# A change to a kernel

A Trainium2 kernel in Tile. Each change is traced through the code before it is run; then its result is given, and at the end why.

## The inputs

From the reference program:

~~~python
D_MODEL = 1024
BATCH = 1
SEQ = 1024
DEPTH = 1
GRID_W = 64
CTX_LEN = 256
MLSTM_HEADS = 4
MLSTM_DH = 128
MLSTM_W = MLSTM_HEADS * MLSTM_DH
MLSTM_CHUNK = 64
QK_CONV = 3
N_GATES = 4 * MLSTM_HEADS
ATTN_HEADS = 8
KV_HEADS = 2
ATTN_DH = 64
ATTN_W = ATTN_HEADS * ATTN_DH
KV_W = KV_HEADS * ATTN_DH
GQA_GROUP = ATTN_HEADS // KV_HEADS
WINDOW = 128
ATTN_BLOCK = 128
ROPE_BASE = 10000.0
ROPE_AXIS_PAIRS = ATTN_DH // 4
MIX_W = MLSTM_W + ATTN_W
IN_SPLITS = (2 * MLSTM_W, 3 * MLSTM_W, 4 * MLSTM_W, 4 * MLSTM_W + N_GATES,
             4 * MLSTM_W + N_GATES + ATTN_W, 4 * MLSTM_W + N_GATES + ATTN_W + KV_W)
IN_COLS = 4 * MLSTM_W + N_GATES + ATTN_W + 2 * KV_W
D_FF = 2816
FFN_CONV = 3
EPS = 1e-6
kernel_name = 'hymba_mlstm_swa_convglu_dit'
_drawn_inputs = setup_inputs
def setup_inputs(seed: int = 0) -> dict:
    key = jax.random.key(seed)
    ks = jax.random.split(key, 20)
    nrm = lambda k, shape, s: jax.random.normal(k, shape, jnp.float32) * s
    f_bias = jnp.linspace(3.0, 6.0, MLSTM_HEADS, dtype=jnp.float32)
    zero_h = jnp.zeros((MLSTM_HEADS,), jnp.float32)
    gate_base = jnp.stack([zero_h, f_bias, zero_h, f_bias]).reshape(-1)
    return {
        'x': nrm(ks[0], (BATCH, SEQ, D_MODEL), 1.0),
        'c': nrm(ks[1], (BATCH, D_MODEL), 1.0),
        'ctx': nrm(ks[2], (BATCH, CTX_LEN, D_MODEL), 1.0),
        'c_ctx': nrm(ks[3], (D_MODEL,), 1.0),
        'w_ada': nrm(ks[4], (DEPTH, D_MODEL, 6 * D_MODEL), 0.5 * D_MODEL ** -0.5),
        'b_ada': nrm(ks[5], (DEPTH, 6 * D_MODEL), 0.02),
        'norm_mix': 1.0 + nrm(ks[6], (DEPTH, D_MODEL), 0.02),
        'norm_ffn': 1.0 + nrm(ks[7], (DEPTH, D_MODEL), 0.02),
        'w_in': nrm(ks[8], (DEPTH, D_MODEL, IN_COLS), D_MODEL ** -0.5),
        'gate_b': gate_base[None, :] + nrm(ks[9], (DEPTH, N_GATES), 0.1),
        'qk_conv_w': nrm(ks[10], (DEPTH, QK_CONV, 2 * MLSTM_W), QK_CONV ** -0.5),
        'qk_conv_b': nrm(ks[11], (DEPTH, 2 * MLSTM_W), 0.02),
        'mlstm_norm': 1.0 + nrm(ks[12], (DEPTH, MLSTM_W), 0.02),
        'attn_sink': nrm(ks[13], (DEPTH, ATTN_HEADS), 0.5),
        'w_out': nrm(ks[14], (DEPTH, MIX_W, D_MODEL), MIX_W ** -0.5),
        'w_up': nrm(ks[15], (DEPTH, D_MODEL, 2 * D_FF), D_MODEL ** -0.5),
        'ffn_conv_w': nrm(ks[16], (DEPTH, FFN_CONV, D_FF), FFN_CONV ** -0.5),
        'ffn_conv_b': nrm(ks[17], (DEPTH, D_FF), 0.02),
        'w_down': nrm(ks[18], (DEPTH, D_FF, D_MODEL), D_FF ** -0.5),
        'final_norm': 1.0 + nrm(ks[19], (D_MODEL,), 0.02),
    }
def setup_inputs(seed=0):
    import zlib
    import numpy as np
    out = dict(_drawn_inputs(seed))
    spreads = {}
    factors = {'ctx': 3.172,
     'norm_mix': 8.0,
     'norm_ffn': 8.0,
     'qk_conv_b': 173.944,
     'mlstm_norm': 32.398,
     'attn_sink': 8.0,
     'ffn_conv_b': 23.414,
     'final_norm': 22.655}
    for name, (base, spread) in spreads.items():
        noise = np.random.default_rng([zlib.crc32(name.encode()), seed]).standard_normal(out[name].shape)
        drawn = base * np.exp(spread * noise) if base else spread * noise
        out[name] = jnp.asarray(drawn.astype(out[name].dtype))
    for name, factor in factors.items():
        out[name] = (out[name] * factor).astype(out[name].dtype)
    return out
~~~

## The kernel

This version passes the check below. Parts that the changes do not touch are left out, as marked.

~~~python
from contextlib import ExitStack
import numpy as np
import concourse.bass as bass
import concourse.tile as tile
from concourse import mybir
F32 = mybir.dt.float32
F32R = mybir.dt.float32r
BF16 = mybir.dt.bfloat16
AF = mybir.ActivationFunctionType
ALU = mybir.AluOpType
AX = mybir.AxisListType
PSUM = bass.MemoryType.PSUM
DRAM = bass.MemoryType.DRAM
P = 128
D = 1024
KT = D // P
SEQ = 1024
CTX = 256
NL = SEQ // P
NC = CTX // P
NCH = NL + NC
H = 4
DH = 128
AH = 8
KVH = 2
ADH = 64
FF = 2816
NF = FF // P
KD = NF // 2
EPS = 1e-6
BIG = 1e30
XW = 272
PB = 6
RATE = 1.4
RATE3 = 0.37
QB = 2
GC = (-1, 1, 3, 5)
NA = 1
LAG = 2
LW3 = 12
FN = 7
TN = 5
SA = 2
LW = 5
WBS = (4, 4, 5, 6)
HB = 5
XB = 6
# ... lines 48 to 54 stand in the diff
               ("qkc", 32), ("ffc", 4 * NF)):
    SP[_n] = (_o, _o + _w)
    _o += _w
NSP = _o
RW = {}
_o = 0
for _n, _w in (("gain", 512), ("gate_b", 16), ("sink", 8), ("fnorm", 1024)):
    RW[_n] = (_o, _o + _w)
    _o += _w
NRW = _o
def build(tc, I, out, dbg=None):
    nc = tc.nc
    dbg = dbg or {}
    V, S, G, T = nc.vector, nc.scalar, nc.gpsimd, nc.tensor
    top = ExitStack()
    cp = top.enter_context(tc.tile_pool(name="cp", bufs=1))
    ident = cp.tile([P, P], F32, name="ident")
    identr = cp.tile([P, P], F32R, name="identr")
    identb = cp.tile([P, P], BF16, name="identb")
    ones = cp.tile([P, P], F32, name="ones")
    amask = cp.tile([P, 2, P], BF16, name="amask")
    nsink = cp.tile([P, AH], F32, name="nsink")
    sp = cp.tile([P, NSP], F32, name="sp")
    ada2 = cp.tile([P, 32], F32, name="ada2")
    scc = cp.tile([P, KT], F32, name="scc")
    eps_t = cp.tile([P, 1], F32, name="eps_t")
    cp.tile([P, 24], F32, name="pad")
    def spc(n, i=0, w=1):
        a = SP[n][0] + i
        return sp[:, a:a + w]
    def rwc(n, i=0, w=None):
        a, b = RW[n]
        return rw[:, a + i:(b if w is None else a + i + w)]
    nc.sync.dma_start(sp[:], I["sp"])
    nc.sync.dma_start(ident[:], I["cst"][:, 0])
    def dump(name, ap):
        if name in dbg:
            nc.sync.dma_start(dbg[name], ap)
    kvp = top.enter_context(tc.tile_pool(name="kvp", bufs=1, space=DRAM))
    kv_d = kvp.tile([NCH, P, 2 * P], F32, name="kv_d")
    q_d = kvp.tile([NL, P, AH, P], F32, name="q_d")
    row_d = kvp.tile([32, P], F32, name="row_d")
    x2_d = [kvp.tile([P, D], F32, name=f"x2_d{b}") for b in range(NL)]
    act_d = {(n, j): kvp.tile([P, 512], F32, name=f"act_{n}_{j}") for n in ("a11", "a12", "a22", "s1", "s2", "s3", "s4")
             for j in range(KD)}
    rstk = ExitStack()
    rp = rstk.enter_context(tc.tile_pool(name="rp", bufs=1, side="right"))
    ym = rp.tile([P, NL, 512], F32, name="ym")
    p1 = ExitStack()
    hps = [p1.enter_context(tc.tile_pool(name=f"hp{n}", bufs=1)) for n in range(2)]
    hl_ = lambda n: [hps[n].tile([P, KT, 512], F32R, name=f"hl{n}{i}", tag=f"hl{n}{i}") for i in range(2)]
    hl = [hl_(0)]
    cstk = ExitStack()
    sr = cstk.enter_context(tc.tile_pool(name="sr", bufs=2, side="right"))
    hcp = cstk.enter_context(tc.tile_pool(name="hcp", bufs=1, side="right"))
    hc = [hcp.tile([P, KT, CTX], F32R, name=f"hc{i}") for i in range(2)]
    def hsl(part, kt, c):
        if c < NC:
            return hc[part][:, kt, c * P:(c + 1) * P]
        c -= NC
        return hl[c // 4][part][:, kt, c % 4 * P:(c % 4 + 1) * P]
    st = p1.enter_context(tc.tile_pool(name="st", bufs=2))
    def load_split(src, w, rawf=None, split=True, alloc=True):
        room = lambda: [st.tile([P, KT, XW], F32R, name=n, tag=n)[:].rearrange("p a b -> p (a b)")[:, :KT * w]
                        .rearrange("p (k f) -> p k f", k=KT) for n in ("wh", "wl")]
        hi, lo = room() if alloc else (None, None)
        raws = {}
        def load(q):
            raws[q] = rawf() if rawf else sr.tile([P, 4, XW], F32, name="wr", tag="wr")
            nc.sync.dma_start(raws[q][:, :, :w], src[:, 4 * q:4 * q + 4, :])
        def cut(q):
            ks, raw = slice(4 * q, 4 * q + 4), raws[q]
            S.copy(hi[:, ks, :w], raw[:, :, :w])
            V.tensor_tensor(out=lo[:, ks, :w], in0=raw[:, :, :w], in1=hi[:, ks, :w].bitcast(F32), op=ALU.subtract)
        if split:
            for q in range(2):
                load(q)
                cut(q)
            return hi, lo
        for q in range(2):
            load(q)
        def rest():
# ... lines 137 to 139 left out
            for q in range(2):
                cut(q)
            return hi, lo
        return rest
    pdk, pkk, plk, pa_ = (ExitStack() for _ in range(4))
    pd = pdk.enter_context(tc.tile_pool(name="pd", bufs=2, space=PSUM, side="right"))
# ... lines 146 to 152 left out
    rope = xp.tile([P, 2, NL, ADH], F32, name="rope", bufs=1)
    p0 = ExitStack()
# ... lines 155 to 171 left out
    V.tensor_reduce(out=sel[:], in_=ident[:].rearrange("p (g v) -> p v g", g=4)[:, 0:2], axis=AX.X, op=ALU.add)
    V.tensor_copy(scc[:], sc[:].rearrange("p (k j) -> p k j", j=2)[:, :, 0])
    xis, pts = {}, {}
    def x_load(c):
        xis[c] = xin.tile([P, D], F32, name="xi", tag="xi")
        src = I["ctx"][c * P:(c + 1) * P, :] if c < NC else I["x"][(c - NC) * P:(c - NC + 1) * P, :]
        nc.sync.dma_start(xis[c][:], src)
# ... lines 179 to 184 left out
    def x_trans(c):
        xi = xis.pop(c)
# ... lines 187 to 191 left out
    def x_evac(c):
        for q, e in enumerate((S.copy, V.tensor_copy)):
            e(xT[:, 4 * q:4 * q + 4, c * P:(c + 1) * P], pts.pop((c, q))[:])
# ... lines 195 to 197 left out
    def ada_load(n, q, cut=1):
# ... lines 199 to 205 left out
        w = 4 // cut
        for i in range(cut):
# ... lines 208 to 211 left out
    def ada_mm(n, q):
# ... lines 213 to 216 left out
        pa, wa = pas[n], wps.pop((n, q))
# ... lines 218 to 234 left out
    def modulate(half, grp, ks=range(4)):
        t0, w, j, dst = ((0, 256, 1, hc), (256, 512, 0, hl[0]), (768, 512, 0, hl[-1]))[grp]
# ... lines 237 to 239 left out
        for kt in kts:
            hhs[kt] = ym[:, 3 + hn[0] % HB, :w]
            hn[0] += 1
            eng = V if kt % 4 in MV[grp] else G
            eng.tensor_scalar(out=hhs[kt], in0=xT[:, kt, t0:t0 + w], scalar1=modG[:, kt, j:j + 1],
                              scalar2=modS[:, kt, j:j + 1], op0=ALU.mult, op1=ALU.add)
        for kt in kts:
# ... lines 247 to 250 left out
    def mm3(ps, st_hi, st_lo, mv_hi, mv_lo, first, last):
        T.matmul(ps, st_hi, mv_hi, start=first, stop=False)
        T.matmul(ps, st_hi, mv_lo, start=False, stop=False)
        T.matmul(ps, st_lo, mv_hi, start=False, stop=last)
# ... lines 255 to 260 left out
        for kt in kts:
            mm3(px[:, :XW], hsl(0, kt, c), hsl(1, kt, c), wX[0][:, kt, :], wX[1][:, kt, :], kt == 0, kt == KT - 1)
    def px_out(c):
        px = pxs.pop(c)
# ... lines 265 to 268 left out
        else:
# ... lines 270 to 273 left out
            for i in range(2):
                G.tensor_tensor(out=ta[:, i].rearrange("p (h e) -> p h e", h=KVH),
# ... lines 276 to 279 left out
            G.tensor_tensor(out=kvv[:, :, 0], in0=tv[:, 0, :, 0], in1=tv[:, 1, :, 1], op=ALU.subtract)
            G.tensor_tensor(out=kvv[:, :, 1], in0=tv[:, 1, :, 0], in1=tv[:, 0, :, 1], op=ALU.add)
        nc.sync.dma_start(kv_d[c], kv[:])
    K0, K1 = range(4), range(4, 8)
    with tc.manual_schedule(engines={mybir.EngineType.PE, mybir.EngineType.DVE, mybir.EngineType.Activation,
                                     mybir.EngineType.Pool}):
        with tc.manual_schedule(engines={mybir.EngineType.SP}):
# ... lines 287 to 324 left out
            hl.append(hl_(1))
# ... lines 326 to 360 left out
    p0.close()
    mstk = ExitStack()
# ... lines 363 to 365 left out
    astk = ExitStack()
# ... lines 367 to 380 left out
    gi, gfl, gw, gd = g80("gi"), g80("gfl"), g80("gw"), g80("gd")
    mh, ml = g80("mh", F32R), g80("ml")
    mhf = mh[:].bitcast(F32)
    def gate_chain():
# ... lines 385 to 437 left out
        V.tensor_tensor(out=fl(gw), in0=fl(a_), in1=fl(me), op=ALU.subtract)
        S.activation(fl(gw), fl(gw), AF.Exp)
        V.tensor_scalar(out=fl(gw), in0=fl(gw), scalar1=float(DH) ** -0.5, scalar2=None, op0=ALU.mult)
# ... lines 441 to 443 left out
    def conv(dst, ps, w, cb):
        S.activation(dst, ps[:, :w], AF.Identity, bias=spc("qkc", cb + 3), scale=spc("qkc", cb + 1))
        V.scalar_tensor_tensor(out=dst[:, 1:w], in0=ps[:, 0:w - 1], scalar=spc("qkc", cb), in1=dst[:, 1:w],
                               op0=ALU.mult, op1=ALU.add)
        V.scalar_tensor_tensor(out=dst[:, 0:w - 1], in0=ps[:, 1:w], scalar=spc("qkc", cb + 2), in1=dst[:, 0:w - 1],
                               op0=ALU.mult, op1=ALU.add)
    def silu(dst, ps, w):
        S.activation(ps[:, :w], dst, AF.Tanh)
        V.scalar_tensor_tensor(out=dst, in0=ps[:, :w], scalar=1.0, in1=dst, op0=ALU.add, op1=ALU.mult)
# ... lines 453 to 456 left out
    def dense(h, wkq, wvo, kT, qT, va):
        def kq(which):
# ... lines 459 to 471 left out
            for kt in range(KT):
                for (sw, part) in parts:
                    for n in range(2):
                        T.matmul(pp[:, 512 * n:512 * n + 512], wkq[sw][:, kt, cs],
                                 hl[n][part][:, kt, :], start=kt == 0 and sw + part == 0, stop=kt == KT - 1 and part == 1)
# ... lines 477 to 481 left out
            later.append((dst, pp, SEQ))
        def vo(b):
# ... lines 484 to 490 left out
            marks.append(V.tensor_copy(ym[:, b, h * DH:(h + 1) * DH], pv[:, DH:2 * DH]).ins)
            while later:
                silu(*later.pop())
# ... lines 494 to 498 left out
        for kt in range(KT):
# ... lines 500 to 505 left out
        silu(*later.pop())
# ... lines 507 to 512 left out
        for b in range(1, NL):
# ... lines 514 to 521 left out
    def mlstm(h, kT, qT, va):
        cbk = tp.tile([P, NL, DH + 1], F32, name="cbk", tag="cbk", bufs=1)
        kwf = tp.tile([P, NCH - 1, DH], F32, name="kwf", tag="kwf", bufs=1)
        hid = tp.tile([P, NL, DH], F32, name="hid", tag="hid", bufs=1)
        hss = tp.tile([P, NL], F32, name="hss", tag="hss")
# ... lines 527 to 530 left out
        def tr(c):
# ... lines 532 to 534 left out
            if c != NC:
                kwb = tp.tile([P, DH], F32, name="kwb", tag="kwb", bufs=3)
                kins[0] = S.activation(kwb[:], pn[:, 0:P], AF.Copy, scale=g1(gw, 1, c)).ins
            if c < NCH - 1:
                V.tensor_scalar(out=kwf[:, c], in0=pn[:, 0:P], scalar1=g1(gw, 0, c), scalar2=None, op0=ALU.mult)
# ... lines 540 to 542 left out
        ahead.append(tr(order[1][1]))
        yield
        prev = None
        for i, c in enumerate(order[1][:-1]):
            pn, kwb = ahead.pop(0)
            if i + 2 < NCH - 1:
                ahead.append(tr(order[1][i + 2]))
            elif i + 2 == NCH - 1:
# ... lines 551 to 554 left out
            elif c == 0:
                nx = cbk[:, NL - 1]
            else:
                nx = cbk[:, c - NC - 1]
            if prev is None:
# ... lines 560 to 564 left out
            if i == FN and fins:
                with tc.issue_after(kins[0]):
                    fins.pop()()
            if i == TN:
                with tc.issue_after(kins[0]):
                    S.activation(yv, yv, AF.Tanh, scale=0.5)
                G.tensor_scalar(out=yv, in0=yv, scalar1=1.0, scalar2=1.0, op0=ALU.add, op1=ALU.mult)
                G.tensor_tensor(out=yv, in0=yv, in1=rwc("gain", h * DH, DH).unsqueeze(1).broadcast_to([P, NL, DH]),
# ... lines 573 to 575 left out
        def step(c, ps):
            T.matmul(ps, kwf[:, c], va[:, c], start=True, stop=True)
            nx = tp.tile([P, E1], F32, name="cst", tag="cst")
            if cf[0] is None:
                V.tensor_copy(nx[:], ps)
            else:
                V.scalar_tensor_tensor(out=nx[:], in0=cf[0], scalar=g1(gd, 0, c), in1=ps, op0=ALU.mult, op1=ALU.add)
            cf[0] = nx[:]
        def first(c):
            b = c - NC
            dm = tp.tile([P, 4, P], F32R, name="dm", tag="dm")
            for d in range(2):
                G.tensor_scalar(out=dm[:, d], in0=ident[:], scalar1=mhf[:, d, c, h:h + 1], scalar2=1.0, op0=ALU.mult, op1=ALU.mult)
                G.tensor_scalar(out=dm[:, 2 + d], in0=ident[:], scalar1=g1(ml, d, c), scalar2=1.0, op0=ALU.mult, op1=ALU.mult)
# ... lines 590 to 601 left out
        def second(c, ee):
# ... lines 603 to 610 left out
            if c < NCH - 1:
                step(c, pj[:, 2 * E1:3 * E1])
# ... lines 613 to 624 left out
        for c in range(NC):
            pn = pl.tile([P, 512], F32, name="pn", tag="l")
            step(c, pn[:, 0:E1])
# ... lines 628 to 636 left out
        def finish():
            S.activation(hss[:], hss[:], AF.Sqrt, bias=eps_t[:], scale=1.0 / DH)
            V.reciprocal(hss[:], hss[:])
            for b in range(NL):
                V.scalar_tensor_tensor(out=yv[:, b], in0=hid[:, b], scalar=hss[:, b:b + 1], in1=yv[:, b],
                                       op0=ALU.mult, op1=ALU.mult)
        if h < H - 1:
            fins.append(finish)
# ... lines 645 to 650 left out
        for kt in range(KT):
# ... lines 652 to 664 left out
    def ada_next():
        if ada_todo:
            g = ada_second(ada_todo.pop(0))
            next(g)
            if ada_prev:
                next(ada_prev.pop())
            ada_prev.append(g)
        elif ada_prev:
            next(ada_prev.pop())
# ... lines 674 to 687 left out
    def qproj(i, b):
        px = pd.tile([P, 512], F32, name="px", tag="d")
        for kt in range(KT):
# ... lines 691 to 694 left out
        if i == 0:
            zs.append(pq.tile([P, 2, 2 * P], F32, name="z", tag="p_", bufs=PB, padded_shape=[P, 2, 320]))
# ... lines 697 to 701 left out
        G.tensor_tensor(out=ta[:].rearrange("p (h e) -> p h e", h=4), in0=q4, in1=rp_(1), op=ALU.mult)
# ... lines 703 to 705 left out
        G.tensor_tensor(out=qv[:, :, 0], in0=qv[:, :, 0], in1=tv[:, :, 1], op=ALU.subtract)
        G.tensor_tensor(out=qv[:, :, 1], in0=qv[:, :, 1], in1=tv[:, :, 0], op=ALU.add)
# ... lines 708 to 719 left out
    def load_wo(kt, eng, pool, tag=None):
# ... lines 721 to 723 left out
        hi, lo = (w4(F32R, "wo4") if tag else pool.tile([P, D], F32R, name=f"wo{n}{kt}") for n in "hl")
# ... lines 725 to 741 left out
    def push(g):
        next(g)
        qpend.append(g)
        if len(qpend) > LAG:
            next(qpend.pop(0), 0)
    qseq = [(i, b) for h_ in range(2) for i in range(2) for b in range(4 * h_, 4 * h_ + 4)]
    def qgen():
        for t, (i, b) in enumerate(qseq):
# ... lines 750 to 752 left out
            for _ in range(-(-len(kgens) // max(2 * NL - 1 - t, 1))):
                push(kgens.pop(0))
            if loads:
                loads.pop(0)()
            if t == 2 * NL - 2:
# ... lines 758 to 773 left out
    for h in range(H):
        if h + 1 < H:
            wkq = load_split(I["w_h"][h + 1, 0], 256)
            late = lambda: wvo.append(load_split(I["w_h"][h + 1, 1], 256))
        else:
            wq = [load_split(I["w_q"][0], 256)]
            late = lambda: wq.append(load_split(I["w_q"][1], 256, lambda: pq.tile([P, 4, 256], F32, name="wr", tag="rga")))
            while ada_todo or ada_prev:
# ... lines 782 to 788 left out
            cstk.close()
            astk.close()
            pq = rstk.enter_context(tc.tile_pool(name="pq", bufs=1, side="right"))
# ... lines 792 to 795 left out
        with tc.manual_schedule(engines={mybir.EngineType.PE}):
            rate = RATE if nh else RATE3
            for n, _ in enumerate(mlstm(h, *cur)):
# ... lines 799 to 803 left out
                if n in (0, 9, 18):
                    with tc.issue_after(marks[-1]) if h == 0 else ExitStack():
                        ada_next()
                debt += rate * (1 + (n == 0))
                while debt > 0:
                    w = next(dn, None)
                    if w is None:
                        break
                    debt -= w
            if nh is None:
                mstk.close()
                plk.close()
# ... lines 816 to 818 left out
                wm = rstk.enter_context(tc.tile_pool(name="wm", bufs=1, side="right"))
# ... lines 820 to 823 left out
                loads += [lambda: load_vv(0), lambda: load_vv(1), lambda: wos.append(load_wo(0, V, wm))]
# ... lines 825 to 830 left out
    p1.close()
    p2 = ExitStack()
# ... lines 833 to 835 left out
    pb_ = ExitStack()
    t3 = pb_.enter_context(tc.tile_pool(name="t3", bufs=2, reuse_waits="tile"))
    xs = {}
    lastk = ExitStack()
# ... lines 840 to 843 left out
    def wout_m(b):
# ... lines 845 to 856 left out
        for n in range(2):
# ... lines 858 to 864 left out
            if n == 1:
                nc.sync.dma_start(x2_d[b][:], xb[:])
            yield
    def wout_f(b):
# ... lines 869 to 873 left out
        nc.sync.dma_start(xb[:], x2_d[b][:])
# ... lines 875 to 878 left out
        for n in range(2):
# ... lines 880 to 885 left out
            if n == 1:
                nc.sync.dma_start(x2_d[b][:], xb[:])
            yield
    class Pair:
        def __init__(self, b, g, r):
            self.b, self.g, self.r = b, g, r
            self.lb, self.hb = max(b - 1, 0), min(b + 1, NL - 1)
# ... lines 893 to 898 left out
        def S(self, j):
# ... lines 900 to 909 left out
            if b > 0:
                T.matmul(band[:, 0:P], identb[:], amask[:, 0], start=False, stop=b == NL - 1)
            if b < NL - 1:
                T.matmul(band[:, (nb - 1) * P:nb * P], identb[:], amask[:, 1], start=False, stop=True)
            self.sv[j] = sps[:, 256:256 + self.nk]
        def mxo(self, j):
            V.tensor_reduce(out=self.nm[:, j:j + 1], in_=self.sv[j], axis=AX.X, op=ALU.max, negate=True)
# ... lines 917 to 922 left out
        def nrm(self):
# ... lines 924 to 928 left out
            for j in range(2):
                w = slice(0, self.nk)
                G.tensor_scalar(out=self.p[j][:, w], in0=self.p[j][:, w], scalar1=self.ss[:, j:j + 1],
# ... lines 932 to 971 left out
    wos += [load_wo(k, (G, V)[k % 2], lw, "w4") for k in range(1, 4)]
# ... lines 973 to 978 left out
    pdk.close()
    pSs = [(pk, "pp"), (pa_.enter_context(tc.tile_pool(name="pS", bufs=1, space=PSUM, side="right")), "s")]
    pairs = [(b, g, r) for b in range(NL) for g in range(KVH) for r in range(2)]
    live = {}
    fill = [wout_m(b) for b in range(1, NL)] + [wout_f(b) for b in range(NA)]
    rate = (13 * 7 + 12 * NA) / (8.0 * (len(pairs) + 2))
    null = type("N", (), {"__getattr__": lambda s, n: (lambda *a: None)})()
    for t in range(len(pairs) + 2):
        blk, sub = divmod(t, 4)
        if sub == 0 and blk < NL:
            if blk + 1 < NL:
                lq = load_q(blk + 1)
            for kt in range(4, 8):
                if WBS[kt - 4] == blk:
                    with tc.issue_after(lq):
                        wos.append(load_wo(kt, G, wop))
        def slot(k=1.0):
            global_debt[0] += rate * k
            while fill and global_debt[0] >= 1.0:
# ... lines 998 to 1000 left out
                except StopIteration:
                    fill.pop(0)
# ... lines 1003 to 1006 left out
        A = live.get(t, null)
        B = live.get(t - 1, null)
        C = live.get(t - 2, null)
# ... lines 1010 to 1038 left out
        live.pop(t - 2, None)
# ... lines 1040 to 1042 left out
    pa_.close()
    lastk.close()
    pkk.close()
    rstk.close()
    rst2 = ExitStack()
    eW = top.enter_context(tc.tile_pool(name="eW", bufs=1, side="right", reuse_waits="tile"))
    hbp = rst2.enter_context(tc.tile_pool(name="hbp", bufs=1, side="right", reuse_waits="tile"))
    hB = [hbp.tile([P, 7, 4, 512], F32R, name=f"hB{i}") for i in range(2)]
    tbk = ExitStack()
    tbp = tbk.enter_context(tc.tile_pool(name="tbp", bufs=1, side="right", reuse_waits="tile"))
    B11, B21, B22, T1, T2, T3, T4 = range(7)
    def split2(hi, lo, src):
        S.copy(hi, src)
        V.tensor_tensor(out=lo, in0=src, in1=hi.bitcast(F32), op=ALU.subtract)
    er = eW.tile([P, 2, 512], F32, name="er")
    e0 = [eW.tile([P, 2, 512], F32R, name=f"e0{n}") for n in "hl"]
    nc.sync.dma_start(er[:], I["w_up"][0, :, 0:2].rearrange("p q k f -> p q (k f)"))
    split2(e0[0][:], e0[1][:], er[:])
    flat = lambda a: a[:].rearrange("p a b -> p (a b)")
    pu = ExitStack()
    pA = pu.enter_context(tc.tile_pool(name="pA", bufs=2, space=PSUM, reuse_waits="tile"))
    pTk = ExitStack()
    pT = pTk.enter_context(tc.tile_pool(name="pT2", bufs=4, space=PSUM, reuse_waits="tile"))
    pOk = ExitStack()
    pO = pOk.enter_context(tc.tile_pool(name="pO2", bufs=2, space=PSUM, reuse_waits="tile"))
    ys, hns, rs, pts, raws, tbs = ({} for _ in range(6))
    sub = lambda e, o, x, y: e.tensor_tensor(out=o, in0=x, in1=y, op=ALU.subtract)
    yslice = lambda b: yTa[:, :, b * P:(b + 1) * P]
    def ysplit_h(b, eng=G):
        ys[b] = [t3.tile([P, 4, P], F32R, name=f"y{n}", tag=f"y{n}", bufs=3 if n == "h" else 2) for n in "hl"]
        eng.copy(ys[b][0][:], yslice(b)) if eng is S else eng.tensor_copy(ys[b][0][:], yslice(b))
    def ysplit_l(b):
        sub(V, ys[b][1][:], yslice(b), ys[b][0][:].bitcast(F32))
    def load_x(b):
        xs[b] = t3.tile([P, D], F32, name="x2", tag="x2")[:]
        nc.sync.dma_start(xs[b], x2_d[b][:])
# ... lines 1079 to 1082 left out
        for kt in range(4):
# ... lines 1084 to 1106 left out
        for kt in (4, 5, 6, 7, 0, 1, 2, 3) if b == 4 else range(KT):
            T.transpose(pts[b][kt // w][:, kt % w], hns[b][:, kt * P:(kt + 1) * P], ident[:])
    def evac(b):
        w = KT // len(pts[b])
        raws[b] = (tbp.tile([P, 2, 4, P], F32, name="raw00") if b == 0 else
                   er[:].rearrange("p a (k t) -> p a k t", k=4) if b == 4 else
                   tbp.tile([P, 2, 4, P], F32, name="raw", tag=f"raw{b // 4}", bufs=2 - b // 4))
        for kt in (4, 5, 6, 7, 0, 1, 2, 3) if b == 4 else range(KT):
# ... lines 1115 to 1120 left out
    def split(eng, b, blk, w, src, defer=False):
        ts = slice(b % 4 * P, b % 4 * P + P)
        hi, lo = (hB[i][:, blk:blk + w, :, ts] for i in range(2))
        (V.tensor_copy if defer else S.copy)(hi, src)
        rest = lambda: sub(eng, lo, src, hi.bitcast(F32))
        return rest if defer else rest()
    def sum1(b):
        sub(V, raws[b - 4][:, 0], raws[b][:, 0], raws[b - 4][:, 0])
    def sum2(b):
        tbs[b] = tbp.tile([P, 1, 4, P], F32, name="tb", tag="tb", bufs=2)
        sub(V, tbs[b][:, 0], raws[b][:, 1], raws[b - 4][:, 0])
    def sum34(b):
        sub(G, raws[b][:, 0], raws[b][:, 1], raws[b][:, 0])
        sub(G, raws[b - 4][:, 1], raws[b - 4][:, 1], tbs[b][:, 0])
# ... lines 1135 to 1139 left out
    def prod(ps, wt, j, blk, first, last, kts=range(4)):
        for kt in kts:
            ks = slice(kt * P, kt * P + P)
            for (sw, part) in ((0, 0), (0, 1), (1, 0)):
                T.matmul(ps[:], wt[sw][:, j, ks], hB[part][:, blk, kt, :], start=first and kt == 0 and sw + part == 0,
# ... lines 1145 to 1147 left out
    fence = tc.manual_schedule(engines={mybir.EngineType.PE, mybir.EngineType.DVE, mybir.EngineType.Activation,
                                        mybir.EngineType.Pool})
    fence.__enter__()
# ... lines 1151 to 1159 left out
    for i, b in enumerate(order):
# ... lines 1161 to 1163 left out
        if prev is not None:
            sq(prev, 1)
        if pp is not None:
            evac(pp)
        if prev is not None:
# ... lines 1169 to 1173 left out
        lo = split(V if b == last else G, pp, B11, 2, raws[pp][:], True) if pp is not None and pp < 4 else None
# ... lines 1175 to 1181 left out
        if pp is not None and pp >= 4:
# ... lines 1183 to 1190 left out
        add1()
        if pp is not None and pp >= 4:
            split_t2(pp)
        nc.sync.dma_start(x2_d[b][:], xs[b])
        if i + 2 < len(order):
            load_x(order[i + 2])
    ps_a = pA.tile([P, 512], F32, name="pa", tag="a")
    prod(ps_a, e0, 0, B11, True, True)
    late()
    sq(4, 1)
    norm_b(4, True)
    evac(7)
    trans(4)
    pOk.close()
    pb_.close()
    p2.close()
    a0p = top.enter_context(tc.tile_pool(name="a0p", bufs=1, reuse_waits="tile"))
    ar0 = a0p.tile([P, 512], F32, name="ar0")
    a0 = [a0p.tile([P, 512], F32R, name=f"a0{n}") for n in "hl"]
    f = ExitStack()
    fr = f.enter_context(tc.tile_pool(name="fr", bufs=1, reuse_waits="tile"))
    fw = f.enter_context(tc.tile_pool(name="fw", bufs=5, reuse_waits="tile"))
    add = lambda e, o, x, y: e.tensor_tensor(out=o, in0=x, in1=y, op=ALU.add)
    def load_R(m):
        R = fr.tile([P, 7, 512], F32, name="R", tag="R")
        nc.sync.dma_start(R[:, 0:4], I["w_up"][m].rearrange("p q k f -> p q (k f)"))
        return R
    def wsplit(R, i, w, eng=V):
        wt = [fw.tile([P, w, 512], F32R, name=f"w{n}{w}", tag=f"w{n}{w}", bufs=5 if w == 2 else 2) for n in "hl"]
        S.copy(wt[0][:], R[:, i:i + w])
        sub(eng, wt[1][:], R[:, i:i + w], wt[0][:].bitcast(F32))
        return wt
    def load_up(m):
        R = load_R(m)
        add(V, R[:, 4], R[:, 3], R[:, 2])
        sub(V, R[:, 5], R[:, 4], R[:, 0])
        sub(G, R[:, 3], R[:, 0], R[:, 3])
        sub(G, R[:, 6], R[:, 1], R[:, 5])
        return [wsplit(R, 0, 2), wsplit(R, 4, 2), wsplit(R, 2, 2), wsplit(R, 6, 1)]
    R = load_R(0)
    add(G, R[:, 4], R[:, 3], R[:, 2])
    sub(G, R[:, 5], R[:, 4], R[:, 0])
    sub(G, R[:, 6], R[:, 1], R[:, 5])
    ps_a2 = pA.tile([P, 512], F32, name="pa2", tag="a")
    prod(ps_a2, e0, 1, B21, True, True)
    split(V, 7, B22, 1, raws[7][:, 1:2])
    sum1(7)
    wB = wsplit(R, 6, 1, V)
    evac(4)
    split(V, 4, B22, 1, raws[4][:, 1:2])
    sum1(4)
    wS = wsplit(R, 4, 2, G)
    S.copy(ar0[:], ps_a[:])
    split_t1(7)
    split_t1(4)
    sum2(7)
    sum2(4)
    split_t2(7)
    split_t2(4)
    pTk.close()
    pB = pu.enter_context(tc.tile_pool(name="pB", bufs=6, space=PSUM, reuse_waits="tile"))
    newp = lambda pool, n, t: pool.tile([P, 512], F32, name=n, tag=t)
    ps0 = {n: newp(pB, "p" + n, "b") for n in "fcbed"}
    prod(ps0["f"], wB, 0, B22, True, True)
    prod(ps0["c"], wS, 0, T1, True, True)
    prod(ps0["b"], wS, 1, T2, True, True)
    sub(G, R[:, 3], R[:, 0], R[:, 3])
    sum34(7)
    sum34(4)
    wA = wsplit(R, 2, 2, V)
    split34(7)
    split34(4)
    prod(ps0["e"], wA, 1, T3, True, True)
# ... lines 1264 to 1270 stand in the diff
        u2 = fs.tile([P, 512], F32, name="u2", tag="u2")
        u3 = fs.tile([P, 512], F32, name="u3", tag="u3", bufs=1)
        av = fs.tile([P, SEQ], F32, name="av", tag="av", bufs=1)
        vt = fs.tile([P, 512], F32, name="vt", tag="vt", bufs=1)
        tt = fs.tile([P, SEQ], F32, name="tt", tag="tt")
        if m == 0:
            a, (c_, b_, f_, e_, d_) = ar0, (ps0[n] for n in "cbfed")
            u2b = fs.tile([P, 512], F32, name="u2b", tag="u2")
            add(V, u2[:], b_[:], ar0[:])
            add(V, ar0[:], ps_a2[:], ar0[:])
            add(V, u2b[:], f_[:], u2[:])
            add(V, u3[:], e_[:], u2[:])
            add(V, av[:, h2_], c_[:], u3[:])
            add(V, av[:, h1], d_[:], u3[:])
            add(V, vt[:], c_[:], u2b[:])
        else:
            sn = fs.tile([P, 512], F32, name="sn", tag="sn")
            a = newp(pA, "pa", "a")
            prod(a, W[0], 0, B11, True, True)
            S.copy(sn[:], a[:])
            c_, b_ = newp(pB, "pc", "b"), newp(pB, "pb", "b")
            prod(b_, W[1], 1, T2, True, True)
            add(V, u2[:], b_[:], sn[:])
            prod(c_, W[1], 0, T1, True, True)
            e_ = newp(pB, "pe", "b")
            prod(e_, W[2], 1, T3, True, True)
            add(V, u3[:], e_[:], u2[:])
            add(V, av[:, h2_], c_[:], u3[:])
            prod(a, W[0], 1, B21, False, True)
            d_ = newp(pB, "pd", "b")
            prod(d_, W[2], 0, T4, True, True)
            add(V, av[:, h1], d_[:], u3[:])
            prod(c_, W[3], 0, B22, False, True)
            add(V, vt[:], c_[:], u2[:])
        S.activation(tt[:], av[:], AF.Identity, bias=w(3), scale=w(1))
        V.scalar_tensor_tensor(out=tt[:, 1:], in0=av[:, 0:SEQ - 1], scalar=w(0), in1=tt[:, 1:], op0=ALU.mult, op1=ALU.add)
        V.scalar_tensor_tensor(out=tt[:, 0:SEQ - 1], in0=av[:, 1:], scalar=w(2), in1=tt[:, 0:SEQ - 1], op0=ALU.mult,
                               op1=ALU.add)
        S.activation(tt[:], tt[:], AF.Gelu_apprx_tanh)
# ... lines 1310 to 1337 stand in the diff
            split2(e0[0][:], e0[1][:], er[:])
# ... lines 1339 to 1359 stand in the diff
    vs = [go.tile([P, 512], F32, name=f"vs{i}") for i in range(4)]
    os_ = [go.tile([P, D], F32, name=f"o{b}") for b in range(NL)]
    rn = [go.tile([P, 3], F32, name=f"rn{b}") for b in range(NL)]
# ... lines 1363 to 1397 stand in the diff
    def norm1(b, d):
        S.activation(jk_(512)[:], os_[b][:, halves[d]], AF.Square, accum_out=rn[b][:, d:d + 1])
        if d == 0:
            V.tensor_scalar(out=rn[b][:, 2:3], in0=rn[b][:, 0:1], scalar1=1.0 / D, scalar2=EPS, op0=ALU.mult, op1=ALU.add)
            G.tensor_tensor(out=os_[b][:, 0:512], in0=os_[b][:, 0:512], in1=fnr[:, 0:512], op=ALU.mult)
    def end1(b):
        o, r = os_[b], rn[b][:, 0:1]
        S.activation(r, rn[b][:, 1:2], AF.Sqrt, bias=rn[b][:, 2:3], scale=1.0 / D)
        V.reciprocal(r, r)
        V.scalar_tensor_tensor(out=o[:, 512:D], in0=o[:, 512:D], scalar=r, in1=fnr[:, 512:D], op0=ALU.mult, op1=ALU.mult)
        S.activation(o[:, 0:512], o[:, 0:512], AF.Copy, scale=r)
        for ns in halves[::-1]:
            nc.sync.dma_start(out[b * P:(b + 1) * P, ns], o[:, ns])
    def end2(b):
        o, r = os_[b], rn[b][:, 0:1]
        S.activation(jk_(D)[:], o[:], AF.Square, accum_out=r)
        S.activation(r, r, AF.Sqrt, bias=eps_t[:], scale=1.0 / D)
        V.reciprocal(r, r)
        V.scalar_tensor_tensor(out=o[:], in0=o[:], scalar=r, in1=fnr[:], op0=ALU.mult, op1=ALU.mult)
        nc.sync.dma_start(out[b * P:(b + 1) * P, :], o[:])
    X, Y = bank
    def after_m2(i):
        scaled(V, tmp_()[:], X[i][:], i, 0)
        norm1(i, 0)
        scaled(G, tmp_()[:], us[i][:], i, 1)
    def after_m5(i):
        t = tmp_()
        add(V, t[:], X[i][:], vs[i][:])
        scaled(G, t[:], t[:], 4 + i, 1)
    def after_m4(i):
        t = tmp_()
        sub(V, t[:], vs[i][:], Y[i][:])
        scaled(V, t[:], t[:], 4 + i, 0)
        end2(4 + i)
    def after_m3(i):
        scaled(V, tmp_()[:], X[i][:], i, 1)
        norm1(i, 1)
        end1(i)
    after = {"m1": lambda i: S.copy(us[i][:], X[i][:]), "m6": lambda i: add(V, us[i][:], Y[i][:], us[i][:]),
             "m2": after_m2, "m7": lambda i: add(V, vs[i][:], Y[i][:], us[i][:]), "m5": after_m5, "m4": after_m4}
    products = [("m1", X, True), ("m6", Y, True), ("m2", X, False), ("m7", Y, True), ("m5", X, True), ("m4", Y, True),
                ("m3", X, False)]
    def dprod(ps, w, ac, i, first, last, fresh):
        js = slice(i * P, i * P + P)
        for n, (sa, sw) in enumerate(((0, 0), (0, 1), (1, 0))):
# ... lines 1443 to 1488 stand in the diff
    f = lambda n: np.asarray(inp[n])
    cols = lambda a: np.ascontiguousarray(a.reshape(-1, P).T)
    w_in = f("w_in")[0]
    r = {}
    r["x"] = np.ascontiguousarray(f("x")[0])
    r["ctx"] = np.ascontiguousarray(f("ctx")[0])
    r["w_ada"] = np.ascontiguousarray(f("w_ada")[0])
    kp = lambda a: a.reshape(KT, P, -1).transpose(1, 0, 2)
    r["w_x"] = np.ascontiguousarray(kp(np.concatenate([w_in[:, 2048:2064], w_in[:, 2576:2832]], 1)))
    wh = np.empty((H, 2, P, KT, 256), np.float32)
    for h in range(H):
        s = slice(h * DH, (h + 1) * DH)
        q, k, v, o = (w_in[:, i * 512:(i + 1) * 512][:, s] for i in range(4))
        wh[h, 0] = kp(np.concatenate([k, q], 1))
        wh[h, 1] = kp(np.concatenate([v, o], 1))
    r["w_h"] = wh
    r["w_q"] = np.stack([kp(w_in[:, 2064 + 256 * i:2320 + 256 * i]) for i in range(2)])
    r["w_out"] = np.ascontiguousarray(f("w_out")[0])
    wu = f("w_up")[0]
    up = np.empty((NF, P, 4, 4, P), np.float32)
    for m in range(NF):
        va, ga = (kp(wu[:, o + m * P:o + (m + 1) * P]) for o in (FF, 0))
        for i, q in enumerate((va[:, :4], va[:, 4:], ga[:, 4:], ga[:, :4])):
            up[m, :, i] = q
    r["w_up"] = up
    r["w_down"] = np.ascontiguousarray(f("w_down")[0])
    sp = np.zeros((P, NSP), np.float32)
    def put(n, a):
        sp[:, SP[n][0]:SP[n][1]] = a
    put("c", np.stack([cols(f("c")[0]), cols(f("c_ctx"))], 2).reshape(P, -1))
    ba = f("b_ada")[0]
    put("bsh_a", cols(ba[0:1024]))
    put("bsc_a", cols(ba[1024:2048]))
    put("nmix", cols(f("norm_mix")[0]))
    put("b2", cols(ba[2048:]))
    put("nffn", cols(f("norm_ffn")[0]))
    qw = np.concatenate([f("qk_conv_w")[0], f("qk_conv_b")], 0).reshape(4, 2, H, P)[:, ::-1]
    put("qkc", qw.transpose(3, 1, 2, 0).reshape(P, 32))
    fw = np.concatenate([f("ffn_conv_w")[0], f("ffn_conv_b")], 0).reshape(4, NF, P)
    put("ffc", fw.transpose(2, 1, 0).reshape(P, 4 * NF))
    r["sp"] = sp
    r["rw"] = np.concatenate([f("mlstm_norm")[0], f("gate_b")[0], f("attn_sink")[0], f("final_norm")])[None]
    i = np.arange(P)
    cst = np.zeros((P, 7, P), np.float32)
    cst[:, 0] = np.eye(P)
    cst[:, 1] = i[:, None] <= i[None]
    cst[:, 2] = i[:, None] >= i[None]
    cst[:, 3] = np.where(i[:, None] <= i[None], 0, BIG)
    cst[:, 4] = np.where(i[:, None] >= i[None], 0, BIG)
    cst[:, 5] = np.where(i[None] >= i[:, None], 0, -BIG)
    cst[:, 6] = np.where(i[None] <= i[:, None], 0, -BIG)
    r["cst"] = cst
    t = np.arange(SEQ)
    inv = (10000.0 ** (-np.arange(16, dtype=np.float32) / 16)).astype(np.float32)
    ang = np.stack([(t // 64).astype(np.float32)[:, None] * inv, (t % 64).astype(np.float32)[:, None] * inv], 1)
    tab = np.stack([np.cos(ang), np.sin(ang)], 0).astype(np.float32)
    tab = np.repeat(tab[:, :, :, None, :], 2, 3).reshape(2, NL, P, ADH)
    r["rope"] = np.ascontiguousarray(tab.transpose(2, 0, 1, 3))
    return r
def kernel(**inputs):
    import concourse.bacc as bacc
    from concourse.bass_utils import run_bass_kernel_spmd
    packed = host_pack(inputs)
    nc = bacc.Bacc("TRN2", target_bir_lowering=False, num_devices=1, dynamic_dma_scratch_size=1024)
    arrays, aps = {}, {}
    for n, a in packed.items():
        a = np.ascontiguousarray(a)
        arrays[f"in_{n}_dram"] = a
        aps[n] = nc.dram_tensor(f"in_{n}_dram", a.shape, mybir.dt.from_np(a.dtype), kind="ExternalInput").ap()
    o = nc.dram_tensor("out_0_dram", (SEQ, D), F32, kind="ExternalOutput").ap()
    with tile.TileContext(nc) as tc:
        build(tc, aps, o)
    r = run_bass_kernel_spmd(nc, [arrays], core_ids=[0])
    return r.results[0]["out_0_dram"].reshape(1, SEQ, D)
~~~

## The check

Each version is built for the chip and then run in the instruction-level simulator with its race detector on. The run must end, and the outputs must be finite and agree with the reference within bounds. A version can fail by a data race, a semaphore race, a deadlock, NaN or inf, wrong values, a read of memory that it has not written, or a refusal by the build. The simulator fills memory that was never written with NaN and refuses most reads of bytes that still belong to an earlier tile. Tile gives a tile its slot at its first write; tiles of one tag take their slots in the order in which the code first writes them, while other ready work may be reordered; a deadlock over slots is found when the kernel is built.

## Change 1, to the kernel above

~~~diff
--- before.py
+++ after.py
@@ -48,7 +48,8 @@
 CUT = 4
 MV = ((1, 3), (1, 3), (1, 3))
 DB = 6
-HEAD, TAIL = 4, 5
+TAIL = 5
+AHEAD = 6
 SP = {}
 _o = 0
 for _n, _w in (("c", 2 * KT), ("bsh_a", KT), ("bsc_a", KT), ("nmix", KT), ("b2", 32), ("nffn", KT),
@@ -1264,7 +1265,8 @@
     prod(ps0["d"], wA, 0, T4, True, True)
     fence.__exit__(None, None, None)
     tbk.close()
-    fs = f.enter_context(tc.tile_pool(name="fs", bufs=2, reuse_waits="tile"))
+    fsk = ExitStack()
+    fs = fsk.enter_context(tc.tile_pool(name="fs", bufs=2, side="right", reuse_waits="tile"))
     def upm(m, W, before):
         w = lambda i: spc("ffc", 4 * m + i)
         h1, h2_ = slice(0, 512), slice(512, 1024)
@@ -1310,28 +1312,37 @@
         V.tensor_tensor(out=tt[:, h1], in0=a[:], in1=tt[:, h1], op=ALU.mult)
         G.tensor_tensor(out=tt[:, h2_], in0=vt[:], in1=tt[:, h2_], op=ALU.mult)
         put = lambda n, src: nc.sync.dma_start(act_d[n, m % KD][:], src)
-        if m < KD:
-            put("a11", tt[:, h1])
+        def store():
+            put(("a11", "a12")[m >= KD], tt[:, h1])
+            if m >= KD:
+                put("a22", tt[:, h2_])
+                return
             s3 = fs.tile([P, 512], F32, name="s3", tag="s3", bufs=1)
             sub(G, s3[:], tt[:, h1], tt[:, h2_])
             put("s3", s3[:])
-        else:
-            put("a12", tt[:, h1])
-            put("a22", tt[:, h2_])
+        def combine():
+            if m < KD:
+                return
             add(G, before[:, h2_], before[:, h2_], tt[:, h2_])
             put("s1", before[:, h2_])
             sub(G, before[:, h1], before[:, h2_], before[:, h1])
             put("s2", before[:, h1])
             sub(G, tt[:, h1], tt[:, h1], before[:, h1])
             put("s4", tt[:, h1])
-        return tt
+        return tt, store, combine
     def wblock(k, d, kt):
         return I["w_down"][(KD * k + kt) * P:(KD * k + kt + 1) * P, 512 * d:512 * d + 512]
-    W = tt = None
+    W = tt = combine = None
     blocks = [m for j in range(KD) for m in (j, j + KD)]
+    sp_order = tc.manual_schedule(engines={mybir.EngineType.SP})
+    sp_order.__enter__()
     for i, m in enumerate(blocks):
         nW = load_up(blocks[i + 1]) if i + 1 < NF else None
-        tt = upm(m, W, tt)
+        if combine:
+            combine()
+        tt, store, combine = upm(m, W, tt)
+        if i + 1 < NF:
+            store()
         W = nW
         if i == NF - 3:
             nc.sync.dma_start(er[:], I["w_down"][0:2 * P, 0:512].rearrange("(k p) f -> p k f", p=P))
@@ -1339,21 +1350,62 @@
             nc.sync.dma_start(ar0[:], act_d["a11", 0][:])
             split2(a0[0][:], a0[1][:], ar0[:])
     f.close()
+    g = ExitStack()
+    gb = g.enter_context(tc.tile_pool(name="gb", bufs=1, reuse_waits="tile"))
+    gr = g.enter_context(tc.tile_pool(name="gr", bufs=3, reuse_waits="tile"))
+    gw = g.enter_context(tc.tile_pool(name="gw", bufs=DB, reuse_waits="tile"))
+    b11 = [er[:, k] if k < 2 else gb.tile([P, 512], F32, name=f"b11_{k}")[:] for k in range(6)]
+    b12, b22 = [], []
+    names = ("m1", "m6", "m2", "m7", "m5", "m4", "m3")
+    steps = [(p, kt) for p in names for kt in range(KD)]
+    got, ops = {}, {0: ([e[:, 0] for e in e0], [a[:] for a in a0])}
+    def load(n):
+        if n == 0 or n >= len(steps):
+            return
+        p, kt = steps[n]
+        blk = {"m1": (0, 0), "m2": (1, 0), "m3": (1, 1)}.get(p)
+        src = {"m1": b11, "m6": b11, "m7": b22, "m5": b12, "m4": b11}.get(p)
+        if src is None:
+            src = gt.tile([P, 512], F32, name="br", tag="br", bufs=3)[:]
+        else:
+            src = src[kt]
+        if blk and n > 1:
+            nc.sync.dma_start(src, wblock(*blk, kt))
+        ar = gr.tile([P, 512], F32, name="ar", tag="ar")
+        nc.sync.dma_start(ar[:], act_d[{"m1": "a11", "m6": "s2", "m2": "a12", "m7": "s3", "m5": "s1", "m4": "a22",
+                                        "m3": "s4"}[p], kt][:])
+        got[n] = src, ar
+    def cut(n):
+        if n in ops:
+            return
+        src, ar = got.pop(n)
+        if n == 1:
+            w = [e[:, 1] for e in e0]
+        else:
+            w = [gw.tile([P, 512], F32R, name=f"d{n}", tag=f"d{n}")[:] for n in "hl"]
+            split2(w[0], w[1], src)
+        if steps[n][0] == "m2":
+            k = steps[n][1]
+            sub(G, b11[k], b11[k], src)
+        ac = [gw.tile([P, 512], F32R, name=f"a{n}", tag=f"a{n}")[:] for n in "hl"]
+        split2(ac[0], ac[1], ar[:])
+        ops[n] = w, ac
+    for n in range(1, 5):
+        load(n)
+        cut(n)
+    store()
+    combine()
+    fsk.close()
     rst2.close()
     pu.close()
-    g = ExitStack()
     pD = g.enter_context(tc.tile_pool(name="pD", bufs=1, space=PSUM, reuse_waits="tile"))
-    gb = g.enter_context(tc.tile_pool(name="gb", bufs=1, reuse_waits="tile"))
-    b11 = [er[:, k] if k < 2 else gb.tile([P, 512], F32, name=f"b11_{k}")[:] for k in range(6)]
-    gr = g.enter_context(tc.tile_pool(name="gr", bufs=3, reuse_waits="tile"))
-    gw = g.enter_context(tc.tile_pool(name="gw", bufs=DB, reuse_waits="tile"))
     gt = g.enter_context(tc.tile_pool(name="gt", bufs=1, reuse_waits="tile"))
     go = g.enter_context(tc.tile_pool(name="go", bufs=1, reuse_waits="tile"))
     bank = [pD.tile([P, 512], F32, name=f"pd{i}") for i in range(8)]
     bank = [[bank[i] for i in sl] for sl in ((1, 2, 7, 4), (5, 6, 3, 0))]
     b11 += [gt.tile([P, 512], F32, name=f"b11_{k}")[:] for k in range(6, KD)]
-    b12 = [gt.tile([P, 512], F32, name=f"b12_{k}")[:] for k in range(KD)]
-    b22 = [gt.tile([P, 512], F32, name=f"b22_{k}")[:] for k in range(KD)]
+    b12 += [gt.tile([P, 512], F32, name=f"b12_{k}")[:] for k in range(KD)]
+    b22 += [gt.tile([P, 512], F32, name=f"b22_{k}")[:] for k in range(KD)]
     gfr = go.tile([P, D], F32, name="gfr")
     fnr = go.tile([P, D], F32, name="fnr")
     us = [go.tile([P, 512], F32, name=f"us{i}") for i in range(4)]
@@ -1363,35 +1415,6 @@
     halves = (slice(0, 512), slice(512, D))
     tmp_ = lambda: go.tile([P, 512], F32, name="tm", tag="tm", bufs=3)
     jk_ = lambda w: go.tile([P, w], F32, name="jk2", tag="jk2", bufs=1)
-    def raw_w(k, d, kt):
-        r = gt.tile([P, 512], F32, name="br", tag="br", bufs=3)
-        nc.sync.dma_start(r[:], wblock(k, d, kt))
-        return r[:]
-    def operands(p, kt):
-        if p == "m1" and kt < 2:
-            w = [e[:, kt] for e in e0]
-            if kt == 0:
-                return w, [a[:] for a in a0]
-        else:
-            if p == "m1":
-                nc.sync.dma_start(b11[kt], wblock(0, 0, kt))
-                src = b11[kt]
-            elif p == "m2":
-                src = raw_w(1, 0, kt)
-                w_late.append(lambda: sub(G, b11[kt], b11[kt], src))
-            elif p == "m3":
-                src = raw_w(1, 1, kt)
-            else:
-                src = {"m6": b11, "m7": b22, "m5": b12, "m4": b11}[p][kt]
-            w = [gw.tile([P, 512], F32R, name=f"d{n}", tag=f"d{n}")[:] for n in "hl"]
-            split2(w[0], w[1], src)
-        ar = gr.tile([P, 512], F32, name="ar", tag="ar")
-        nc.sync.dma_start(ar[:], act_d[{"m1": "a11", "m6": "s2", "m2": "a12", "m7": "s3", "m5": "s1", "m4": "a22",
-                                        "m3": "s4"}[p], kt][:])
-        ac = [gw.tile([P, 512], F32R, name=f"a{n}", tag=f"a{n}")[:] for n in "hl"]
-        split2(ac[0], ac[1], ar[:])
-        return w, ac
-    w_late = []
     def scaled(e, dst, src, b, d):
         e.tensor_tensor(out=dst, in0=src, in1=gfr[:, halves[d]], op=ALU.mult)
         add(e, os_[b][:, halves[d]], dst, os_[b][:, halves[d]])
@@ -1443,46 +1466,44 @@
             T.matmul(ps[:], ac[sa][:, js], w[sw], start=first and n == 0, stop=last and n == 2,
                      skip_group_check=not fresh)
     todo = []
+    load(5)
     sums = {1 + k * 8 // 5: k for k in range(KD)}
     for t, (p, ps, fresh) in enumerate(products):
-        ops = {}
-        def step(kt, tiles):
-            if kt not in ops:
-                ops[kt] = operands(p, kt)
-            for i in tiles:
-                dprod(ps[i], *ops[kt], i, fresh and kt == 0, kt == KD - 1, fresh)
         for kt in range(KD if p != "m3" else KD - TAIL):
             n = KD * t + kt
-            if p == "m1" and kt < HEAD:
-                for tiles in ((0, 1), (2, 3)) if kt == HEAD - 1 else ((0, 1),):
-                    for k in range(HEAD) if tiles[0] else (kt,):
-                        step(k, tiles)
-            else:
-                step(kt, range(4))
-            k = sums.get(n)
-            if k is not None:
+            load(n + AHEAD)
+            cut(n)
+            for i in range(4):
+                dprod(ps[i], *ops[n], i, fresh and kt == 0, kt == KD - 1, fresh)
+            del ops[n]
+            if n + 2 in sums:
+                k = sums[n + 2]
                 nc.sync.dma_start(b22[k], wblock(1, 1, k))
                 nc.sync.dma_start(b12[k], wblock(0, 1, k))
+            if n in sums:
+                k = sums[n]
                 sub(G, b22[k], b22[k], b12[k])
                 sub(G, b12[k], b12[k], b11[k])
                 add(G, b11[k], b22[k], b11[k])
-            while w_late:
-                w_late.pop()()
-            if n == KD + 2:
-                for b in range(NL):
-                    nc.sync.dma_start(os_[b][:], x2_d[b][:])
-            if n == KD:
+            if KD + 6 <= n < KD + 6 + NL:
+                b = n - KD - 6
+                nc.sync.dma_start(os_[b][:], x2_d[b][:])
+            if n == KD + 4:
                 nc.sync.dma_start(gfr[:], row(3))
+            if n == KD + 5:
                 nc.sync.dma_start(fnr[:], I["rw"][0:1, 536:NRW].broadcast_to([P, D]))
             if todo and (kt % 2 == 0 or p == "m3"):
                 todo.pop(0)()
         if p != "m3":
             assert not todo
             todo = [lambda i=i, p=p: after[p](i) for i in range(4)]
+    for n in range(len(steps) - TAIL, len(steps)):
+        cut(n)
     for i in range(4):
-        for kt in range(KD - TAIL, KD):
-            step(kt, (i,))
+        for n in range(len(steps) - TAIL, len(steps)):
+            dprod(X[i], *ops[n], i, False, n == len(steps) - 1, False)
         after_m3(i)
+    sp_order.__exit__(None, None, None)
     g.close()
     top.close()
 def host_pack(inp):
~~~

### Trace

**Step 1. The hunks.**
- Hunk 1: `HEAD` goes; `AHEAD = 6` is added.
- Hunk 2: pool `fs` moves to the right side, under its own stack `fsk`.
- Hunk 3: the tail of `upm` becomes closures `store` and `combine`; `combine` of a block is traced one trip later; an SP `manual_schedule` opens.
- Hunk 4: pools `gb`, `gr` (tag `ar`, 3 slots), `gw` (tags `dh`, `dl`, `ah`, `al`, 6 slots each) open before `rst2.close()`; `load(n)` and `cut(n)` run for n = 1..4; then the last `store()`, `combine()`, `fsk.close()`.
- Hunk 5: `raw_w`, `operands`, `w_late` are removed.
- Hunk 6: `load(5)`, `load(n + AHEAD)`, `cut(n)`; `b22`/`b12` loads move two trips ahead; `os_`, `gfr`, `fnr` loads move later; the tail uses `ops`.

**Step 2. Deferred `combine`.** Blocks run 0, 11, 1, 12, …, 10, 21. `tt` has 2 slots. Trip 1 (m = 11): `tt` in slot 1, `before` in slot 0. Trip 2: `combine()` of m = 11 stands before `upm(1, …)`, so it finishes with slot 0 before the new `tt` takes it. `s3` of m = 0 was stored on trip 0, before `before` is overwritten; `a12`, `a22` are stored before `sub(G, tt[:, h1], …)`. Last trip, i = 21: `store()` is skipped and runs after the four early cuts, then `combine()`, both before `fsk.close()`. Slot use is sound.

**Step 3. Pool nesting and space.** Right side: `eW`, `hbp`, then `fs` after `tbk.close()`; `fsk.close()` precedes `rst2.close()`. During the new overlap, per partition: `hB` 2×7×4×512×4 B = 112 KiB; `fs` u2 4, u3 2, av 4, vt 2, tt 8, sn 4, s3 2 = 26; `eW` 12; `a0p` 6; `gb` 8; `gr` 6; `gw` 24×2 = 48 KiB. That sums to 218 KiB. The passing up-phase holds 112 + 26 + 12 + 6 plus `fr` 14 and `fw` 5×4×2 + 2×2×2 = 48, also 218. The new set `gb + gr + gw` = 62 equals `fr + fw` = 62 exactly, 63,488 B each, and opens after `f.close()`. No growth.

**Step 4. Early loads.** n = 1: `src = b11[1] = er[:, 1]`, no weight DMA (`n > 1` false), `w = e0[:, 1]`, written at `i == NF - 3`. n = 2..4 load `b11[2..4]` in `gb`; n = 1..4 load `act_d["a11", 1..4]`, stored on trips 2..8. `gt` is not touched, as `src` is not None for m1. Each `load` is followed at once by its `cut`, which releases `ar`. Slots held until the matmuls: `ah`/`al` 4 of 6, `dh`/`dl` 3 of 6. Closed.

**Step 5. How many `ar` tiles are loaded ahead of their cuts?** `load(5)`, then trip n does `load(n + 6)`, `cut(n)`.
- Trip 0: `load(6)`; `cut(0)` returns. Trips 1..4: `load(7)`..`load(10)`; `cut` returns, since ops 1..4 exist.
- Trip 5: `load(11)`, then `cut(5)`.
So ar5..ar11 are traced before `cut(5)`: seven tiles on three slots. ar8 needs ar5's slot, freed by `split2(ac[0], ac[1], ar[:])` in `cut(5)` on ACT and DVE. That cut needs only ar5, `b11[5]` and a `gw` slot, none of which stands behind load(8) on SP. An SP stall alone is no cycle; it needs a cut that depends on a later SP instruction. With SP order pinned by `sp_order`, `load(n + 6)` cannot issue its `ar` DMA before cut(n + 3) has read its `ar`. Everything traced on SP after it on trip n waits for cut(n + 3).

**Step 6. Can cut(n + 3) run before trip n's SP tail?** The m1 cuts need only loads. The m6 cuts (n = 11 + k) read `b11[k]` after `add(G, b11[k], b22[k], b11[k])`, which needs the `b22[k]`/`b12[k]` DMAs. `sums` keys, k = 0..10: 1, 2, 4, 5, 7, 9, 10, 12, 13, 15, 17. DMAs stand on trip key − 2.
- k = 0: key 1, DMA trip −1. The loop starts at n = 0, where `n + 2 = 2` gives k = 1. No trip has `n + 2 == 1`.
So `b22[0]` and `b12[0]` get no DMA in the loop. The diff shows `load(5)` and `sums = …` between `todo = []` and the loop, with no preload. The passing code loaded them under `sums.get(1)`; that line is removed. Lines 1406–1408 of the changed version allocate only.

**Step 7. Following it.** Trip 1: `1 in sums`, k = 0: `sub(G, b22[0], b22[0], b12[0])` reads two fresh `gt` tiles, `b22_0` and `b12_0`, that nothing has written. The pool `gt` opens in space freed from earlier pools, so the bytes are either never written or belong to an earlier tile; the simulator refuses a read of the latter. At this late phase SBUF has been nearly full (218 KiB, step 3), so the bytes almost surely belong to earlier tiles such as `hB`. Whether the builder refuses a read before write, the Trainium skill does not say; the instruction also writes `b22[0]`, while `b12[0]` is only read there and first written by the next `sub`.

**Step 8. A slot deadlock found at build would come first; is there one?** DMA for k on trip key − 2 waits on cut(key + 1). Needs: cut(11 + j) needs sum j. k = 7: trip 10, waits cut(13), which needs sum 2. k = 10: trip 15, waits cut(18), needs sum 7 (DMA trip 10). k = 9: trip 13, cut(16), sum 5. Each needs an earlier DMA. cut(18) also needs a `gw` slot, from tile 12, freed by trip-12 matmuls. No cycle.
- `os_` loads: trips 17..24; `gfr` trip 15, `fnr` trip 16. First readers are `after_m2`, run during m7 (n ≥ 33). Written in time.
- `br`, 3 slots: m2 loads n = 22..32; br25 needs cut(22) including `sub(G, b11[0], b11[0], src)`, which waits on cut(11)'s read. load(25) is on trip 19, already gated on cut(22). cut(22) needs `gw` slot of tile 16, whose matmuls need sum 5. Acyclic.
- `after` work on V and G sits between cuts but reads only PSUM, `os_`, `gfr`, loaded long before.
- Tail: n = 72..76 loaded on trips 66..70; five `gw` slots of six.

**Step 9. Remaining places.** In `cut`, the comprehension's `n in "hl"` has its own scope, so `steps[n]` is intact. m4 reads `b11[k]` after m2's subtraction, as before. m6 uses `s2` of j = 10 only after the final `combine()`, traced earlier on SP. The dropped `HEAD` ordering changes no start flag: kt = 0 starts each bank. The PE work of m1 waits for PSUM freed by `pu.close()`, as before.

**Step 10. Weighing.** No deadlock is found and space is unchanged. The certain fault, on every schedule, is the missing load of `b22[0]` and `b12[0]`: `sub(G, b22[k], b22[k], b12[k])` on trip 1 reads tiles never written under their names. The forecast is a refused read of unwritten or stale memory; a build refusal for a read of an unslotted tile is the second possibility.

Verdict before the run: it reads memory that it has not written, or goes out of bounds (chance of passing: 3 in 100).

### Result

The version read memory that it had not written, or went out of bounds.

~~~text
RuntimeError: Attempt to read data for sbuf tensor b22_0_11539 (id: 1382) accessed memory that's potentially conflicting with
  - hB0_7892 (line 1051, 
~~~

## Trying a fix

Step 6 found it. The message names `b22_0_11539` (id 1382) as the tensor read; `hB0_7892`, with line 1051, is the earlier tile whose bytes conflict, and the list is cut there. The repair must load `b22[0]` and `b12[0]` before the `sub` of trip 1; no other key is missed.

~~~diff
--- before.py
+++ after.py
@@ -1468,4 +1468,6 @@
     todo = []
     load(5)
+    nc.sync.dma_start(b22[0], wblock(1, 1, 0))
+    nc.sync.dma_start(b12[0], wblock(0, 1, 0))
     sums = {1 + k * 8 // 5: k for k in range(KD)}
     for t, (p, ps, fresh) in enumerate(products):
~~~

Both tiles get their first write from a DMA, so the sums at key 1 read loaded weights; keys 2 to 17 already load two trips ahead. The two transfers wait only for the freed space of earlier tiles, not for a later SP instruction, and add no tile or byte. The remaining risk is a fault the refused read hid. Chance of passing: 88 in 100.

The patched version passed the check.

The run confirms that the two added DMAs cure the fault: `b22[0]` and `b12[0]` hold weights before trip 1. It was not run on a chip. The patch gives up no part of the change and needs no second place. The forecast's "wait only for the freed space of earlier tiles" is false: under `sp_order` they also stand behind `load(5)`. That they wait for no later SP instruction holds.

## Why change 1 failed

The deciding rule is the simulator's, as the message reports it: most reads through a tile, this `sub`'s among them, are refused while its bytes still belong to an earlier tile. No write had made the bytes of `b22[0]` its own before the `sub` read them. The same `sub` stands in the passing kernel, protected by the two DMAs just above it under `k = sums.get(n)`.

By the code a chip would be harmed too (not run): leftover data replaces two `w_down` blocks and enters m7 through `b22[0]`, m5 through `b12[0]`, m6 and m4 through `b11[0]`.

The trace in hindsight. Step 6 decided it: "No trip has `n + 2 == 1`". Step 7 left open whose bytes were read and whether the builder would refuse; the message shows a refused read against bytes of `hB0`, not a refusal by the build. Three statements do not hold as written. Step 9's "kt = 0 starts each bank" is too broad: the flag is `fresh and kt == 0`, so m2 and m3 start no bank. Step 8 says that the `after` work "reads only PSUM, `os_`, `gfr`"; it also reads `us` (in `after_m2`), `vs` (in `after_m5`), and `rn` and `fnr` (in `end2`). Step 6 says "The m1 cuts need only loads"; from cut(7) on they also need a `gw` slot that earlier matmuls free, since cuts 1..6 fill the six `ah`/`al` slots. The patched version adds two DMAs and passes, so in the check, whose build decides slots and space, no second fault shows in the slot and space questions of steps 2, 3, 5 and 8.

To carry over. When a load is moved d trips ahead of its consumer by testing `n + d` against a key set, list the keys smaller than the loop's first `n + d` and check that a prologue or the first trip loads them.
